# A change to a kernel

A Trainium2 kernel in raw Bass. Each change is traced through the code before it is run; then its result is given, and at the end why.

## The inputs

From the reference program:

~~~python
D_MODEL = 1024
BATCH = 1
SEQ = 256
DEPTH = 1
DEC_BATCH = 1
DEC_SEQ = 1024
PAST_LEN = 256
GRID_W = 64
N_HEADS = 8
HEAD_DIM = 64
V_DIM = 2 * HEAD_DIM
ATTN_WIDTH = N_HEADS * V_DIM
D_HYENA = D_MODEL // 2
HYENA_ORDER = 2
FILTER_EMB = 33
FILTER_HIDDEN = 64
D_FF = 4 * D_MODEL
ROPE_THETA = 10000.0
EPS = 1e-6
Q_BLOCK = 128
DECAY_TARGET = 1e-2
FAST_DECAY_PCT = 0.3
SLOW_DECAY_PCT = 1.5
Q_COLS = N_HEADS * 2 * HEAD_DIM
K_COLS = N_HEADS * 2 * HEAD_DIM
V_COLS = N_HEADS * V_DIM
HY_COLS = 3 * D_HYENA
GATE_COLS = 2 * D_MODEL
IN_COLS = Q_COLS + K_COLS + V_COLS + HY_COLS + GATE_COLS
SPLITS = (Q_COLS, Q_COLS + K_COLS, Q_COLS + K_COLS + V_COLS, Q_COLS + K_COLS + V_COLS + HY_COLS)
kernel_name = "diff_hyena_prefix_dit_step"
~~~

The reference program's inputs, by name, type and shape:

~~~text
x_prompt: float32 [1, 256, 1024]
x_sample: float32 [1, 1024, 1024]
cache_k: float32 [1, 1, 256, 8, 2, 64]
cache_v: float32 [1, 1, 256, 8, 128]
c: float32 [1, 1024]
c_ctx: float32 [1024]
w_ada: float32 [1, 1024, 6144]
b_ada: float32 [1, 6144]
norm1_g: float32 [1, 1024]
norm2_g: float32 [1, 1024]
w_in: float32 [1, 1024, 6656]
lam_q1: float32 [1, 64]
lam_k1: float32 [1, 64]
lam_q2: float32 [1, 64]
lam_k2: float32 [1, 64]
attn_subln_g: float32 [1, 128]
conv_w: float32 [1, 3, 1536]
conv_b: float32 [1, 1536]
filt_w1: float32 [1, 33, 64]
filt_b1: float32 [1, 64]
filt_w2: float32 [1, 64, 64]
filt_b2: float32 [1, 64]
filt_w3: float32 [1, 64, 2048]
filt_freq: float32 [1, 64]
hy_bias: float32 [1, 2, 512]
w_br_attn: float32 [1, 1024, 1024]
w_br_hy: float32 [1, 512, 1024]
w_out: float32 [1, 1024, 1024]
w_up: float32 [1, 1024, 4096]
w_down: float32 [1, 4096, 1024]
final_g: float32 [1024]
~~~

## The kernel

This version passes the check below. Parts that the changes do not touch are left out, as marked.

~~~python
from contextlib import ExitStack, contextmanager
import math
import numpy as np
import concourse.bass as bass
from concourse import mybir
F32 = mybir.dt.float32
F32R = mybir.dt.float32r
ALU = mybir.AluOpType
ACT = mybir.ActivationFunctionType
AX = mybir.AxisListType
P = 128
D = 1024
KD = D // P
CTX, LAT, PAST = 256, 1024, 256
T = CTX + LAT
# ... lines 16 to 30 left out
FIRST_ADA = 2 * KD
# ... lines 32 to 36 left out
    def sb(self, name, shape, dt=F32):
        return self.ctx.enter_context(self.nc.sbuf_tensor(f"{self.name}_{name}", shape, dt))
    def bank(self, name):
        return self.ctx.enter_context(self.nc.psum_tensor(f"{self.name}_{name}", [P, 512], F32))
    def sem(self, name):
        self.sems.append(self.nc.alloc_semaphore(name=f"{self.name}_{name}"))
        return self.sems[-1]
# ... lines 44 to 57 left out
def stage_consts(nc, g):
    LAM_INIT = 0.8 - 0.6 * math.exp(0.0)
    with stage(nc, "cst") as st:
        loaded, cleared, made, sig, done, lam_mm, lam_e = (
            st.sem(n) for n in ("loaded", "cleared", "made", "sig", "done", "lam_mm", "lam_e"))
        raw = st.sb("cond", [P, KD, 2])
# ... lines 64 to 67 left out
        bank = st.bank("b")
# ... lines 69 to 95 left out
        def _(dve):
            n = [0]
            def step(ins):
# ... lines 99 to 158 left out
        st.sem(n) for n in ("squared", "summed", "token_sums", "var_done", "std_done", "rstd_done", "diag_done",
                            "spread", "xn_done", "hf_done", "hi_done", "lo_done"))
# ... lines 161 to 189 left out
        mm = pe.matmul(b.p_sum[:, t:t + 1], b.acc[:, t * P:(t + 1) * P], g.ones[:, 0:1], start=True, stop=True)
    mm.then_inc(b.token_sums, 1)
    pe.wait_ge(b.diag_done, 1)
    for c, (at, n) in enumerate(CHUNKS):
# ... lines 194 to 202 left out
        for c, (at, n) in enumerate(CHUNKS):
# ... lines 204 to 206 left out
        for s, (at, n) in enumerate(SEGS):
# ... lines 208 to 221 left out
def products(pe, out, w_hi, w_lo, x_hi, x_lo, first, last):
    pe.matmul(out, w_hi, x_hi, start=first, stop=False)
    pe.matmul(out, w_hi, x_lo, start=False, stop=False)
    return pe.matmul(out, w_lo, x_hi, start=False, stop=last)
def stage_project(nc, g, h_hi, h_lo):
# ... lines 227 to 229 left out
    with stage(nc, "prj") as st:
        raw = [st.sb(f"raw{s}", [P, KD, P]) for s in range(2)]
# ... lines 232 to 236 left out
        bank = [st.bank(f"b{i}") for i in range(BANKS)]
# ... lines 238 to 241 left out
        raw_in = [st.sem(f"raw_in{s}") for s in range(2)]
# ... lines 243 to 249 left out
        def _(sp):
            def load(n, s):
                sp.dma_start(raw[s][:], g.d["w_proj"][n]).then_inc(raw_in[s], 16)
            def load_ada(n, s):
                sp.dma_start(wa[s][:], g.d["w_adaT"][n]).then_inc(wa_in[s], 16)
            def store(n, s):
                sp.wait_ge(evac, n * NC + NC + BANKS)
                sp.dma_start(g.projT[n], ob[s][:]).then_inc(stored[s], 16)
# ... lines 258 to 344 left out
def stage_values(nc, g, h_hi, h_lo):
    NB = D // 512
# ... lines 347 to 349 left out
    with stage(nc, "val") as st:
        raw = [st.sb(f"raw{j}", [P, KD // 2, 512]) for j in range(2)]
# ... lines 352 to 354 left out
        bank = [st.bank(f"b{i}") for i in range(4)]
        raw_in = [st.sem(f"raw_in{j}") for j in range(2)]
# ... lines 357 to 365 left out
        def _(sp):
            def load(n, j):
                rows = slice(j * (KD // 2), (j + 1) * (KD // 2))
                sp.dma_start(raw[j][:], g.d["w_v"][n, :, rows, :]).then_inc(raw_in[j], 16)
# ... lines 370 to 487 left out
def stage_attention(nc, g, o_all, l0_all):
    with stage(nc, "att") as st:
# ... lines 490 to 496 left out
        q_hi, q_lo = ([st.sb(f"q{x}{s}", [P, T], F32R) for s in range(2)] for x in ("hi", "lo"))
        k_hi, k_lo = ([st.sb(f"k{x}{s}", [P, KEYS], F32R) for s in range(2)] for x in ("hi", "lo"))
# ... lines 499 to 636 left out
        def _(act):
# ... lines 638 to 645 left out
            def move(i, u, r):
# ... lines 647 to 650 left out
                act.activation(aT[u % 2][:, at:at + nb], bank_a[:, 0:nb * P], ACT.Copy).then_inc(moved_a, 1)
            def split_head(i, s, first):
# ... lines 653 to 655 left out
                act.activation(q_hi[s][:], q_raw[s][:], ACT.Copy).then_inc(split, 1)
                act.wait_ge(rotated, 2 * (2 * i + s) + 2)
                act.activation(k_hi[s][:], k_raw[s][:], ACT.Copy).then_inc(split, 1)
            def output(i, u):
                act.wait_ge(pv, i * PAIR + u + 1)
                act.activation(o_all[:, bass.ds(i * PAIR + u, 1), :].rearrange("p u e -> p (u e)"), bank_b[:, 0:VD],
                               ACT.Copy).then_inc(o_out, 1)
# ... lines 663 to 686 left out
        def _(dve):
# ... lines 688 to 730 left out
            dve.tensor_tensor(q_lo[0][:], q_raw[0][:], q_hi[0][:], ALU.subtract).then_inc(q0_split, 1)
# ... lines 732 to 737 left out
def stage_attn_norm(nc, g, o_all, l0_all):
# ... lines 739 to 742 left out
    with stage(nc, "an") as st:
# ... lines 744 to 747 left out
        squared, summed, small, stdd, scaled, turned, out = (
            st.sem(n) for n in ("squared", "summed", "small", "stdd", "scaled", "turned", "out"))
# ... lines 750 to 774 left out
        def _(dve):
# ... lines 776 to 786 left out
            for n in range(N):
                m = dve.tensor_scalar(o_all[:, n], o_all[:, n], scale[:, n:n + 1], VD ** 0.5, ALU.mult, ALU.mult)
                if n % G == G - 1:
                    m.then_inc(scaled, 1)
        @block.tensor
        def _(pe):
            for n in range(NG):
                pe.wait_ge(scaled, n + 1)
# ... lines 795 to 797 left out
                    mm = pe.transpose(banks[n % 4][:, j * P:(j + 1) * P], o_all[:, n * G + j], g.ident[:])
                mm.then_inc(turned, 1)
LAT_FT, CTX_FT = LAT // P, CTX // P
FTILES = LAT_FT + CTX_FT
# ... lines 802 to 807 stand in the diff
FWD_U = 2 * LAT_FT + 1
INV_U = 4 * HALF_T[0] + 1
TWO_PI_HI = 6.28125
TWO_PI_LO = 2 * math.pi - TWO_PI_HI
ROUND = 1.5 * 2.0 ** 23
PI_F = 3.1415925
def even_tile(j):
    return j < LAT_FT // 2 if j < LAT_FT else j - LAT_FT < CTX_FT // 2
# ... lines 816 to 819 left out
def stage_filter_net(nc, g, h_hi, h_lo, w3_hi, w3_lo):
# ... lines 821 to 823 left out
    with stage(nc, "net") as st:
# ... lines 825 to 829 left out
        bank = [st.bank(f"b{i}") for i in range(len(MLP_CH))]
        loaded, mlp_mm, mlp, hs, w3s, fix = (st.sem(x) for x in ("loaded", "mlp_mm", "mlp", "hs", "w3s", "fix"))
        block = st.block()
        @block.sync
        def _(sp):
            for dst, src in ((emb[:], g.d["emb"]), (w1[:], g.d["filt_w1"]), (w2[:], g.d["filt_w2"]),
                             (vec[:], g.d["filt_vec"]), (w3[:], g.d["filt_w3"])):
                sp.dma_start(dst, src).then_inc(loaded, 16)
        @block.tensor
        def _(pe):
            pe.wait_ge(loaded, 16 * LOADS)
# ... lines 841 to 848 left out
        def _(act):
            act.wait_ge(loaded, 16 * LOADS)
            act.activation(w3_hi[:], w3[:], ACT.Copy).then_inc(w3s, 1)
# ... lines 852 to 855 left out
            act.activation(h_hi[:], h[:], ACT.Copy).then_inc(hs, 1)
        @block.gpsimd
        def _(pool):
            pool.wait_ge(w3s, 1)
            pool.tensor_tensor(w3_lo[:], w3[:], w3_hi[:], ALU.subtract).then_inc(w3s, 1)
            pool.wait_ge(w3s, 2)
        @block.vector
        def _(dve):
            dve.wait_ge(loaded, 16 * LOADS)
# ... lines 865 to 884 left out
            dve.tensor_tensor(h_lo[:], h[:], h_hi[:], ALU.subtract).then_inc(hs, 1)
            dve.wait_ge(hs, 2)
def stage_filters(nc, g, h_hi, h_lo, w3_hi, w3_lo):
    NB = 3
    UN = filter_units()
    with stage(nc, "flt") as st:
        decay = st.sb("decay", [P, 2 * HT, CH])
        wf = st.sb("wf", [P, FTILES])
        cb = st.sb("cb", [P, 2, CH])
        t = st.sb("t", [P, 4, CH])
        eo = [st.sb(f"eo{s}", [P, 5, CH]) for s in range(2)]
        wa = [st.sb(f"wa{s}", [P, KD, P]) for s in range(2)]
        pm = st.bank("mod")[:, 0:FIRST_ADA * 2].rearrange("p (u s) -> p u s", s=2)
# ... lines 898 to 915 stand in the diff
        EARLY = {8: 0, 15: 1}
        ADA_BY_PAIR = [2, 2, 2, 2, 2, 0, 0, 2, 2, 2]
        assert sum(ADA_BY_PAIR) == FIRST_ADA
        PAIRS = HALF_T[0] + HALF_T[1]
# ... lines 920 to 942 left out
        def _(sp):
            def load_ada(n):
                if n >= 2:
                    sp.wait_ge(ada_mm, n - 1)
                sp.dma_start(wa[n % 2][:], g.d["w_ada"][n]).then_inc(ada_in[n % 2], 16)
            first_order = sum(ADA_BY_PAIR[:PAIRS])
            sp.dma_start(decay[:], g.d["decay"]).then_inc(loaded, 16)
# ... lines 950 to 970 stand in the diff
                for n in range(sum(ADA_BY_PAIR[:k]), sum(ADA_BY_PAIR[:k + 1])):
                    pe.wait_ge(ada_in[n % 2], 16 * (n // 2 + 1))
                    for kk in range(KD):
                        mm = pe.matmul(pm[:, n, :], wa[n % 2][:, kk], g.silu[:, kk], start=(kk == 0),
                                       stop=(kk == KD - 1))
                    mm.then_inc(ada_mm, 1)
            def taps_of(o, p):
                k = o * PAIRS + p
                if k:
                    pe.wait_ge(mixed, k)
                for i in range(4):
                    tile = 2 * p + i // 2
                    mm = products(pe, bank[i][:], h_hi[:, tile * P:(tile + 1) * P], h_lo[:, tile * P:(tile + 1) * P],
                                  w3_hi[:, i % 2, o], w3_lo[:, i % 2, o], True, True)
                mm.then_inc(taps, 1)
            for o in range(2):
                for p in range(len(EARLY) if o else 0, PAIRS):
                    taps_of(o, p)
                    modulation(o * PAIRS + p)
                for u, (j, c) in enumerate(UN):
# ... lines 991 to 1013 stand in the diff
                if k:
                    act.wait_ge(mixed, k)
                for i in range(2):
                    a = act.activation(cb[:, i], bank[2 * i + 1][:], ACT.Copy)
                a.then_inc(copied, 1)
            def split(o, p):
                k = o * PAIRS + p
                act.wait_ge(made, k + 1)
                for i, x in enumerate(slots(p)):
                    act.activation(x_hi[:, x], eo[k % 2][:, i], ACT.Copy).then_inc(split_hi, 1)
            for o in range(2):
                if o:
                    act.wait_ge(spec_mm, len(UN))
                    split(1, 0)
                else:
                    copy(0, 0)
                for p in range(o, PAIRS):
# ... lines 1031 to 1042 stand in the diff
                pool.dma_start(g.spec[o, j, :, c, :], ob[m % OB][:]).then_inc(stored[m % OB], 16)
            for o in range(2):
                for p in range(PAIRS):
                    for i, x in enumerate(slots(p)):
                        pool.wait_ge(split_hi, o * SLOTS[PAIRS] + SLOTS[p] + i + 1)
                        pool.tensor_tensor(x_lo[:, x], eo[(o * PAIRS + p) % 2][:, i], x_hi[:, x], ALU.subtract
# ... lines 1049 to 1061 stand in the diff
        def _(dve):
            dve.wait_ge(loaded, 16 * LOADS)
            done = [0]
            def step(ins):
                ins.then_inc(step_done, 1)
                done[0] += 1
                dve.wait_ge(step_done, done[0])
            def pair(o, p):
                k = o * PAIRS + p
                eo_k = eo[k % 2]
                if k >= 2:
                    dve.wait_ge(split_lo, slots_before(k - 1))
                dve.wait_ge(copied, k + 1)
# ... lines 1075 to 1077 left out
                a.then_inc(mixed, 1)
                dve.wait_ge(mixed, k + 1)
# ... lines 1080 to 1095 left out
                dve.sem_inc(made, 1)
            for o in range(2):
                for p in range(len(EARLY) if o else 0, PAIRS):
                    pair(o, p)
                for u, (j, c) in enumerate(UN):
# ... lines 1101 to 1103 left out
                    dve.wait_ge(spec_mm, m + 1)
                    if m >= OB:
                        dve.wait_ge(stored[m % OB], 16 * (m // OB))
                    dve.tensor_scalar(ob[m % OB][:], bank[4 + m % NB][:], wf[:, j:j + 1], None, ALU.mult
                                      ).then_inc(scaled, 1)
            dve.wait_ge(ada_mm, FIRST_ADA)
            for s in range(2):
                a = dve.tensor_tensor(g.mod[:, 0:FIRST_ADA, s], pm[:, :, s], g.bada[:, 0:FIRST_ADA], ALU.add)
            a.then_inc(mod_done, 1)
            dve.wait_ge(mod_done, 1)
# ... lines 1114 to 1123 left out
def stage_turn(nc, g, z):
    with stage(nc, "tu") as st:
        conv = st.sb("conv", [P, 2 * CHT, T])
        x1 = st.sb("x1", [P, 2, HT, CH])
        bank = [st.bank(f"b{i}") for i in range(4)]
# ... lines 1129 to 1133 left out
        def _(sp):
# ... lines 1135 to 1140 left out
            sp.wait_ge(x1_out, 16 * HT)
# ... lines 1142 to 1154 left out
        def _(act):
            for n, (src, tile, mirror) in enumerate(JOBS):
                act.wait_ge(turned, n + 1)
                dst = x1[:, mirror, tile] if src else z[mirror][:, tile]
                act.activation(dst, bank[n % 4][:], ACT.Copy).then_inc(moved, 1)
# ... lines 1160 to 1162 left out
NU = FWD_U + INV_U
def runs_after_unit(m):
    o, u = divmod(m, NU)
    if u < FWD_U - 1:
        n = u + 1
    elif u == FWD_U - 1:
        n = FWD_RUNS
    elif u < NU - 1:
        n = FWD_RUNS + u - FWD_U + 1
# ... lines 1172 to 1201 stand in the diff
        def spectra(j):
# ... lines 1203 to 1218 stand in the diff
                for j in range(FTILES):
                    if j in (0, LAT_FT):
                        pe.wait_ge(fold_lo, o * HT + (HT if j else HALF_T[0]))
                    n = o * FTILES + j
                    if n >= 2:
                        pe.wait_ge(fwd_read, n - 1)
                    for c in range(2):
                        hi, lo = (e_hi, e_lo) if even_tile(j) == (c == 0) else (o_hi, o_lo)
                        if j < LAT_FT:
                            unit, at, tiles = 2 * j + c, 0, range(HALF_T[0])
# ... lines 1229 to 1238 stand in the diff
                    if n >= 2:
                        pe.wait_ge(q_read, n - 1)
                    for q in range(2):
                        for half in range(2):
                            hi, lo = (gs_hi, gs_lo) if half else (gc_hi, gc_lo)
                            odd = half ^ q
                            if i < HALF_T[0]:
                                unit, at = FWD_U + 4 * i + 2 * q + half, 0
                                tiles = range(LAT_FT // 2 * odd, LAT_FT // 2 * (odd + 1))
# ... lines 1248 to 1268 stand in the diff
                act.activation(o_hi[:, n % HT], scr[n % 2][:, 1], ACT.Copy).then_inc(fold_hi, 1)
            def split_product(n):
                j = n % FTILES
# ... lines 1272 to 1302 stand in the diff
                    act.activation(p_sb[n % 2][:], bank[4 + 2 * (n % 2)][:], ACT.Copy).then_inc(p_copied, 1)
                if o == 0:
                    split_fold(2 * HT - 1)
        @block.gpsimd
        def _(pool):
            def load_spec(n):
                o, j = divmod(n, FTILES)
                if n >= 2:
                    pool.wait_ge(fwd_read, n - 1)
                pool.dma_start(spec[n % 2][:, 0:spectra(j)], g.spec[o, j, :, 0:spectra(j), :]
# ... lines 1313 to 1330 stand in the diff
                    pool.wait_ge(bias_in, 16)
                pool.wait_ge(g_lo, 2 * (o + 1) * FTILES)
                for i in range(HT):
                    n = o * HT + i
                    if i >= 2:
# ... lines 1336 to 1346 stand in the diff
            def step(ins):
                ins.then_inc(step_sem, 1)
                n_steps[0] += 1
                dve.wait_ge(step_sem, n_steps[0])
            def fold(n):
                if n >= 2:
                    dve.wait_ge(fold_lo, n - 1)
# ... lines 1354 to 1375 stand in the diff
                    w, sp_, c, s = scr[n % 2], spec[n % 2], bank[2 * (n % 2)], bank[2 * (n % 2) + 1]
                    dve.wait_ge(runs, o * RUNS + 2 * j + 2)
                    dve.wait_ge(spec_in[n % 2], 16 * (n // 2 + 1))
                    if n >= 2:
                        dve.wait_ge(g_lo, 2 * n - 2)
                    dve.tensor_tensor(w[:, 0], c[:], sp_[:, 0], ALU.mult)
                    dve.tensor_tensor(w[:, 1], s[:], sp_[:, 1], ALU.mult)
                    dve.tensor_tensor(w[:, 2], s[:], sp_[:, SPEC - 1 if spectra(j) == SPEC else 0], ALU.mult)
                    dve.tensor_tensor(w[:, 3], c[:], sp_[:, 1], ALU.mult).then_inc(fwd_read, 1)
# ... lines 1385 to 1398 stand in the diff
                        dve.wait_ge(gate_in[i % 2], 16 * (i // 2 + 1))
                    dve.tensor_tensor(z[0][:, i], p_sb[n % 2][:], q[:], ALU.add)
                    dve.tensor_tensor(z[1][:, i], p_sb[n % 2][:], q[:], ALU.subtract).then_inc(q_read, 1)
                    dve.wait_ge(q_read, n + 1)
                    for h in range(2):
                        a = dve.tensor_tensor(z[h][:, i], z[h][:, i], scr[n % 2][:, 2 + h], ALU.add)
                    if o == 0:
                        step(a)
                        for h in range(2):
                            a = dve.tensor_tensor(z[h][:, i], z[h][:, i], gate[i % 2][:, h], ALU.mult)
                    a.then_inc(zdone, 1)
# ... lines 1410 to 1417 stand in the diff
        x2 = st.sb("x2", [P, CHT, T])
        o = st.sb("o", [P, CHT, T])
        bank = [st.bank(f"b{i}") for i in range(4)]
        x_in, turned, gated, stored = (st.sem(x) for x in ("x_in", "turned", "gated", "stored"))
        LAT_JOBS = 2 * HALF_T[0]
# ... lines 1423 to 1450 left out
def stage_merge(nc, g):
    K = HEADS + CHT
    with stage(nc, "mg") as st:
        o_raw = [st.sb(f"oraw{s}", [P, T]) for s in range(RAW)]
        o_hi, o_lo = (st.sb(x, [P, K, T], F32R) for x in ("ohi", "olo"))
        raw = [st.sb(f"raw{s}", [P, K, P]) for s in range(2)]
# ... lines 1457 to 1459 left out
        bank = [[st.bank(f"{x}{c}") for c in range(NC)] for x in "ah"]
        raw_in, gate_in, stored = ([st.sem(f"{n}{s}") for s in range(2)] for n in ("raw_in", "gate_in", "stored"))
        o_in = [st.sem(f"o_in{s}") for s in range(RAW)]
        hi_done, lo_done, o_h, o_l, sig, mm, gated, summed = (
            st.sem(x) for x in ("hi_done", "lo_done", "oh_h", "oh_l", "sig", "mm", "gated", "summed"))
        block = st.block()
        @block.sync
        def _(sp):
            def load_w(n, s):
                sp.dma_start(raw[s][:], g.d["w_br"][n]).then_inc(raw_in[s], 16)
# ... lines 1470 to 1494 left out
        def _(act):
            def weights(n):
                s = n % 2
                act.wait_ge(raw_in[s], 16 * (n // 2 + 1))
                if n >= 2:
                    act.wait_ge(mm, NC * (n - 1))
                act.activation(w_hi[s][:], raw[s][:], ACT.Copy).then_inc(hi_done, 1)
# ... lines 1502 to 1506 left out
            for k in range(K):
                act.wait_ge(o_in[k % RAW], 16 * (k // RAW + 1))
                act.activation(o_hi[:, k], o_raw[k % RAW][:], ACT.Copy).then_inc(o_h, 1)
# ... lines 1510 to 1516 left out
        def _(pool):
            def weights(n):
                pool.wait_ge(hi_done, n + 1)
                pool.tensor_tensor(w_lo[n % 2][:], raw[n % 2][:], w_hi[n % 2][:], ALU.subtract).then_inc(lo_done, 1)
# ... lines 1521 to 1545 left out
        def _(dve):
            dve.wait_ge(hi_done, 1)
            dve.tensor_tensor(w_lo[0][:], raw[0][:], w_hi[0][:], ALU.subtract).then_inc(lo_done, 1)
            for k in range(K):
                dve.wait_ge(o_h, k + 1)
                dve.tensor_tensor(o_lo[:, k], o_raw[k % RAW][:], o_hi[:, k], ALU.subtract).then_inc(o_l, 1)
# ... lines 1552 to 1559 left out
def stage_out(nc, g, x1):
    with stage(nc, "ou") as st:
        m_raw = [st.sb(f"mraw{s}", [P, T]) for s in range(RAW)]
        m_hi, m_lo = (st.sb(x, [P, KD, T], F32R) for x in ("mhi", "mlo"))
        raw = [st.sb(f"raw{s}", [P, KD, P]) for s in range(2)]
        w_hi = [st.sb(f"whi{s}", [P, KD, P], F32R) for s in range(2)]
        w_lo = [st.sb(f"wlo{s}", [P, KD, P], F32R) for s in range(2)]
        bank = [st.bank(f"b{i}") for i in range(BANKS)]
        raw_in = [st.sem(f"raw_in{s}") for s in range(2)]
        m_in = [st.sem(f"m_in{s}") for s in range(RAW)]
        x_in, hi_done, lo_done, m_h, m_l, mm, added = (
            st.sem(x) for x in ("x_in", "hi_done", "lo_done", "m_h", "m_l", "mm", "added"))
# ... lines 1572 to 1658 left out
def stage_mlp(nc, g, x1, h_hi, h_lo):
    GT = 4
# ... lines 1661 to 1669 left out
    with stage(nc, "ml") as st:
        raw = [st.sb(f"raw{s}", [P, KD, P]) for s in range(2)]
# ... lines 1672 to 1676 left out
        bank = [st.bank(f"b{i}") for i in range(BANKS)]
        raw_in = [st.sem(f"raw_in{s}") for s in range(2)]
        hi_done, lo_done, mm, relu, squared, u_h, u_l, added = (
            st.sem(x) for x in ("hi_done", "lo_done", "mm", "relu", "squared", "u_h", "u_l", "added"))
        block = st.block()
        @block.sync
        def _(sp):
            def load(n, s):
                sp.dma_start(raw[s][:], g.d["w_mlp"][n]).then_inc(raw_in[s], 16)
# ... lines 1686 to 1741 left out
        def _(pe):
# ... lines 1743 to 1749 left out
            with pe.Fori(0, GROUPS) as i:
                for k in range(U):
                    s = k % 2
                    pe.wait_ge(lo_done, i * U + k + 1)
                    for n in range(1 if k < UP_U else PER_DOWN):
                        for c, (at, m) in enumerate(CHUNKS):
                            o = k * NC + c if k < UP_U else UP_O + ((k - UP_U) * PER_DOWN + n) * NC + c
                            free(i, o)
                            if k < UP_U:
                                ops = [(kk, h_hi[:, kk, at:at + m], h_lo[:, kk, at:at + m]) for kk in range(KD)]
                            else:
                                if k == UP_U and n == 0:
                                    pe.wait_ge(u_l, i * UP_O + (UP_U - 1) * NC + c + 1)
                                ops = [(n * GT + kk, u_hi[:, kk, at:at + m], u_lo[:, kk, at:at + m])
# ... lines 1764 to 1795 left out
def stage_final(nc, g, x1):
    with stage(nc, "fi") as st:
        nrm = norm_buffers(st)
        scaled, stored = st.sem("scaled"), st.sem("stored")
        block = st.block()
        @block.sync
        def _(sp):
            for k in range(KD):
                sp.wait_ge(scaled, k + 1)
# ... lines 1805 to 1813 left out
        def _(dve):
            norm_sum_dve(dve, g, nrm)
            dve.wait_ge(nrm.spread, 1)
            for k in range(KD):
# ... lines 1818 to 1821 left out
                m.then_inc(scaled, 1)
# ... lines 1823 to 1853 left out
            h_hi = hs.sb("hi", [P, KD, T], F32R)
            h_lo = hs.sb("lo", [P, KD, T], F32R)
# ... lines 1856 to 1873 left out
                h_hi = hs.sb("hi", [P, KD, T], F32R)
                h_lo = hs.sb("lo", [P, KD, T], F32R)
# ... lines 1876 to 1886 left out
    return np.ascontiguousarray(np.stack([u, d], axis=1)).reshape(-1, P, KD, P)
def head_order(w):
    return w.reshape(w.shape[:-1] + (-1, 2, 2, 16)).swapaxes(-3, -2).reshape(w.shape)
def rope_tables():
# ... lines 1891 to 1899 left out
    return {n: a.astype(np.float32) for n, a in t.items()}
# ... lines 1901 to 1904 left out
    return np.concatenate([even, np.arange(1, L, 2)])
def filter_times(L):
    if L == CTX:
        return np.arange(L)
# ... lines 1909 to 1914 stand in the diff
def filter_tables():
    out = []
    for j, c in filter_units():
        L, jj = (LAT, j) if j < LAT_FT else (CTX, j - LAT_FT)
        f = frequencies(L)[jj * P:(jj + 1) * P].astype(np.float64)
        t = np.arange(L // 2 if L == LAT else L, dtype=np.float64)
        ang = math.pi * t[:, None] * f[None, :] / L
        a = np.sin(ang) if c == 1 else np.cos(ang)
        if L == LAT and even_tile(j) and c != 1:
            a[0] = 1.0
        if L == LAT and not even_tile(j) and c == 1:
            a[0] = np.sin(math.pi * f / 2)
        if c == 2:
            a[:, 0] = np.where(t % 2 == 0, 1.0, -1.0)
        out.append(table_tiles(a))
    return np.stack(out).astype(np.float32)
def hyena_tables():
    def cs(L, times, freqs, sine):
        ang = math.pi * (times[:, None] + 0.5) * freqs[None, :] / L
        a = np.sin(ang) if sine else np.cos(ang)
        if sine and freqs[0] == 0:
            a[:, 0] = np.sin(math.pi * (times + 0.5))
        return a
    fl, fc = frequencies(LAT).astype(np.float64), frequencies(CTX).astype(np.float64)
    tl, tc = np.arange(LAT // 2, dtype=np.float64), np.arange(CTX // 2, dtype=np.float64)
    out = [table_tiles(cs(LAT, tl, fl[j * P:(j + 1) * P], c)) for j in range(LAT_FT) for c in range(2)]
    out.append(np.stack([cs(CTX, tc, fc[j * P:(j + 1) * P], c) for j in range(CTX_FT) for c in range(2)], axis=1))
    half = LAT // 2
    for i in range(HALF_T[0]):
        for q in range(2):
            for sine in range(2):
                odd = sine ^ q
                out.append(table_tiles(cs(LAT, tl[i * P:(i + 1) * P], fl[half * odd:half * (odd + 1)], sine).T))
    out.append(np.stack([cs(CTX, tc, fc[P * (s ^ q):P * (s ^ q) + P], s).T for q in range(2) for s in range(2)],
                        axis=1))
    return np.stack(out).astype(np.float32)
def filter_rows():
    embs, decays = [], []
    bands = (EMB - 1) // 2
    deltas = np.linspace(math.log(1e-2) / 0.3, math.log(1e-2) / 1.5, CH, dtype=np.float32).astype(np.float64)
    for L in (LAT, CTX):
        k = filter_times(L)
        t = np.linspace(0.0, 1.0, L, dtype=np.float32).astype(np.float64)[k]
        w = (np.float32(2.0 * math.pi) * np.arange(L, dtype=np.float32) / np.float32(L)).astype(np.float64)[k]
        f = np.linspace(1e-4, bands - 1, bands, dtype=np.float32).astype(np.float64)
        embs.append(np.concatenate([t[None], np.cos(f[:, None] * w), -np.sin(f[:, None] * w)]))
        decays.append(np.exp(-t[:, None] * np.abs(deltas)))
    wf = np.concatenate([np.full((P, LAT_FT), 1.0 / LAT), np.full((P, CTX_FT), 1.0 / CTX)], axis=1)
    wf[0, 0] *= 0.5
    wf[0, LAT_FT] *= 0.5
    decay = np.concatenate(decays).reshape(-1, P, CH).transpose(1, 0, 2)
    return {n: np.ascontiguousarray(a, dtype=np.float32)
            for n, a in (("emb", np.concatenate(embs, axis=1)), ("decay", decay), ("wf", wf))}
def lay_out(i):
# ... lines 1969 to 1971 left out
    a = {
# ... lines 1973 to 1976 left out
        "w_ada": units(i["w_ada"][0][:, :FIRST_ADA * P]),
        "w_adaT": np.ascontiguousarray(i["w_ada"][0][:, FIRST_ADA * P:].T).reshape(-1, P, D),
        "cond_rows": np.ascontiguousarray(np.broadcast_to(np.stack([i["c_ctx"], i["c"][0]]), (P, 2, D))),
        "w_proj": units(np.concatenate([head_order(w_in[:, :k_end]), w_in[:, v_end:]], axis=1)),
        **rope_tables(),
        "cache_kT": np.ascontiguousarray(head_order(i["cache_k"][0, 0]).reshape(PAST, HEADS, P).transpose(1, 2, 0)),
        "cache_v": np.ascontiguousarray(i["cache_v"][0, 0].reshape(PAST // P, P, HEADS, VD).transpose(2, 1, 0, 3)),
        "lam": np.concatenate([i["lam_q1"], i["lam_q2"], i["lam_k1"], i["lam_k2"]], axis=1),
# ... lines 1985 to 1991 stand in the diff
        "hy_bias": np.ascontiguousarray(np.broadcast_to(i["hy_bias"][0], (P, 2, CH))),
        "conv": np.ascontiguousarray(np.stack([*i["conv_w"][0], i["conv_b"][0]]).reshape(4, 3 * CHT, P)
                                     .transpose(2, 1, 0)),
        "subln": np.ascontiguousarray(i["attn_subln_g"].reshape(P, 1)),
        "w_v": np.ascontiguousarray(w_in[:, k_end:v_end].reshape(KD, P, D // 512, 512).transpose(2, 1, 0, 3)),
# ... lines 1997 to 2016 left out
~~~

## The check

Each version is built for the chip and then run in the instruction-level simulator with its race detector on. The run must end, and the outputs must be finite and agree with the reference within bounds. A version can fail by a data race, a semaphore race, a deadlock, NaN or inf, wrong values, a read of memory that it has not written, or a refusal by the build. The simulator fills memory that was never written with NaN and refuses most reads of bytes that still belong to an earlier tile.

## Change 1, to the kernel above

~~~diff
--- before.py
+++ after.py
@@ -802,6 +802,7 @@
 HALF_T = [LAT // 2 // P, CTX // 2 // P]
 HT = sum(HALF_T)
 KU = 4
+TAB_SLOTS = 5
 SPEC = 3
 FILT_LAT_U, FILT_CTX_U = 2 * LAT_FT + 1, 2 * CTX_FT + 1
 N_FILT_U = FILT_LAT_U + FILT_CTX_U
@@ -898,18 +899,15 @@
         NL = 4 * HALF_T[0] + 1
         NX = 4 * HALF_T[1]
         x_hi, x_lo = st.sb("xhi", [P, NL + NX, CH], F32R), st.sb("xlo", [P, NL + NX, CH], F32R)
-        raw = [st.sb(f"raw{s}", [P, KU, P]) for s in range(2)]
-        t_hi = [st.sb(f"thi{s}", [P, KU, P], F32R) for s in range(2)]
-        t_lo = [st.sb(f"tlo{s}", [P, KU, P], F32R) for s in range(2)]
+        tab = [st.sb(f"tab{s}", [P, 2, KU, P], F32R) for s in range(TAB_SLOTS)]
         OB = 4
         ob = [st.sb(f"ob{s}", [P, CH]) for s in range(OB)]
         bank = [st.bank(f"b{i}") for i in range(4 + NB)]
-        (loaded, taps, copied, mixed, split_hi, split_lo, tab_hi, tab_lo, spec_mm, scaled, step_done, made, ada_mm,
-         mod_done) = (st.sem(x) for x in (
-            "loaded", "taps", "copied", "mixed", "split_hi", "split_lo", "tab_hi", "tab_lo", "spec_mm", "scaled",
-            "step_done", "made", "ada_mm", "mod_done"))
+        (loaded, taps, copied, mixed, split_hi, split_lo, spec_mm, scaled, step_done, made, ada_mm, mod_done) = (
+            st.sem(x) for x in ("loaded", "taps", "copied", "mixed", "split_hi", "split_lo", "spec_mm", "scaled",
+                                "step_done", "made", "ada_mm", "mod_done"))
         ada_in = [st.sem(f"ada_in{s}") for s in range(2)]
-        raw_in = [st.sem(f"raw_in{s}") for s in range(2)]
+        tab_in = [st.sem(f"tab_in{s}") for s in range(TAB_SLOTS)]
         stored = [st.sem(f"stored{s}") for s in range(OB)]
         block = st.block()
         LOADS = 2
@@ -950,21 +948,11 @@
             sp.dma_start(wf[:], g.d["wf"]).then_inc(loaded, 16)
             for n in range(2):
                 load_ada(n)
-            total = 2 * len(UN)
-            for m in range(2):
-                sp.dma_start(raw[m][:], g.d["filt_tab"][m]).then_inc(raw_in[m], 16)
             for n in range(2, first_order):
                 load_ada(n)
-            for m in range(total):
-                if m == len(UN) - 2:
-                    for n in range(first_order, first_order + 2):
-                        load_ada(n)
-                if m == len(UN):
-                    for n in range(first_order + 2, FIRST_ADA):
-                        load_ada(n)
-                if m + 2 < total:
-                    sp.wait_ge(tab_lo, m + 1)
-                    sp.dma_start(raw[m % 2][:], g.d["filt_tab"][(m + 2) % len(UN)]).then_inc(raw_in[m % 2], 16)
+            sp.wait_ge(spec_mm, len(UN) - 2)
+            for n in range(first_order, FIRST_ADA):
+                load_ada(n)
         @block.tensor
         def _(pe):
             def modulation(k):
@@ -991,23 +979,19 @@
                     m = o * len(UN) + u
                     if o == 0 and u in EARLY:
                         taps_of(1, EARLY[u])
-                    pe.wait_ge(tab_lo, m + 1)
+                    pe.wait_ge(tab_in[m % TAB_SLOTS], 16 * (m // TAB_SLOTS + 1))
+                    t_hi, t_lo = (tab[m % TAB_SLOTS][:, h] for h in range(2))
                     if u == 0:
                         pe.wait_ge(split_lo, (o + 1) * SLOTS[PAIRS])
                     if m >= NB:
                         pe.wait_ge(scaled, m - NB + 1)
                     ops = operands(j, c)
                     for k, x in enumerate(ops):
-                        mm = products(pe, bank[4 + m % NB][:], t_hi[m % 2][:, k], t_lo[m % 2][:, k], x_hi[:, x],
-                                      x_lo[:, x], k == 0, k == len(ops) - 1)
+                        mm = products(pe, bank[4 + m % NB][:], t_hi[:, k], t_lo[:, k], x_hi[:, x], x_lo[:, x], k == 0,
+                                      k == len(ops) - 1)
                     mm.then_inc(spec_mm, 1)
         @block.scalar
         def _(act):
-            def table(m):
-                act.wait_ge(raw_in[m % 2], 16 * (m // 2 + 1))
-                if m >= 2:
-                    act.wait_ge(spec_mm, m - 1)
-                act.activation(t_hi[m % 2][:], raw[m % 2][:], ACT.Copy).then_inc(tab_hi, 1)
             def copy(o, p):
                 k = o * PAIRS + p
                 act.wait_ge(taps, k + 1)
@@ -1031,12 +1015,16 @@
                     if p + 1 < PAIRS and not (o and p + 1 < len(EARLY)):
                         copy(o, p + 1)
                     split(o, p)
-                for u in range(len(UN)):
-                    if o == 0 and u in EARLY:
+                for u in EARLY:
+                    if o == 0:
                         copy(1, EARLY[u])
-                    table(o * len(UN) + u)
         @block.gpsimd
         def _(pool):
+            total = 2 * len(UN)
+            def load_table(m):
+                pool.dma_start(tab[m % TAB_SLOTS][:], g.d["filt_tab"][m % len(UN)]).then_inc(tab_in[m % TAB_SLOTS], 16)
+            for m in range(TAB_SLOTS):
+                load_table(m)
             def store(m):
                 pool.wait_ge(scaled, m + 1)
                 o, (j, c) = m // len(UN), UN[m % len(UN)]
@@ -1049,13 +1037,10 @@
                                            ).then_inc(split_lo, 1)
                 for u in range(len(UN)):
                     m = o * len(UN) + u
-                    if m >= 2:
-                        store(m - 2)
-                    pool.wait_ge(tab_hi, m + 1)
-                    pool.tensor_tensor(t_lo[m % 2][:], raw[m % 2][:], t_hi[m % 2][:], ALU.subtract
-                                       ).then_inc(tab_lo, 1)
-            for m in range(2 * len(UN) - 2, 2 * len(UN)):
-                store(m)
+                    pool.wait_ge(spec_mm, m + 1)
+                    if m + TAB_SLOTS < total:
+                        load_table(m + TAB_SLOTS)
+                    store(m)
             for s in range(OB):
                 pool.wait_ge(stored[s], 16 * (2 * len(UN) // OB))
         @block.vector
@@ -1172,30 +1157,32 @@
     else:
         n = RUNS
     return o * RUNS + n
-def next_units(o, j=None, tile=None):
+def units_before(o, j=None, tile=None):
     if j is not None:
-        u = [2 * j, 2 * j + 1] if j < LAT_FT else [FWD_U - 1] if j == FTILES - 1 else []
+        u = [] if j in (0, FTILES - 1) else [2 * j - 2, 2 * j - 1]
+    elif tile == 0:
+        u = [FWD_U - 1]
     else:
-        u = [FWD_U + 4 * tile + k for k in range(4)] if tile < HALF_T[0] else [NU - 1]
-    return [m for m in (o * NU + x + 2 for x in u) if m < 2 * NU]
+        u = [FWD_U + 4 * tile - 4 + k for k in range(4)] if tile <= HALF_T[0] else []
+    if j == 0 and o:
+        u = [NU - 1 - NU]
+    return [o * NU + x for x in u]
 def stage_hyena(nc, g, z):
     with stage(nc, "hy") as st:
         e_hi, e_lo, o_hi, o_lo = (st.sb(x, [P, HT, CH], F32R) for x in ("ehi", "elo", "ohi", "olo"))
         gc_hi, gc_lo, gs_hi, gs_lo = (st.sb(x, [P, FTILES, CH], F32R) for x in ("gchi", "gclo", "gshi", "gslo"))
-        raw = [st.sb(f"raw{s}", [P, KU, P]) for s in range(2)]
-        t_hi = [st.sb(f"thi{s}", [P, KU, P], F32R) for s in range(2)]
-        t_lo = [st.sb(f"tlo{s}", [P, KU, P], F32R) for s in range(2)]
+        tab = [st.sb(f"tab{s}", [P, 2, KU, P], F32R) for s in range(TAB_SLOTS)]
         spec = [st.sb(f"spec{s}", [P, SPEC, CH]) for s in range(2)]
         scr = [st.sb(f"scr{s}", [P, 4, CH]) for s in range(2)]
         gate = [st.sb(f"gate{s}", [P, 2, CH]) for s in range(2)]
         p_sb = [st.sb(f"p{s}", [P, CH]) for s in range(2)]
         bias = st.sb("bias_b", [P, 2, CH])
         bank = [st.bank(f"b{i}") for i in range(8)]
-        names = ("bias_in", "runs", "tab_hi", "tab_lo", "folded", "fold_hi", "fold_lo", "fwd_read", "g_ready", "g_hi",
-                 "g_lo", "biased", "p_copied", "q_read", "zdone", "step")
-        (bias_in, runs, tab_hi, tab_lo, folded, fold_hi, fold_lo, fwd_read, g_ready, g_hi, g_lo, biased, p_copied,
-         q_read, zdone, step_sem) = (st.sem(x) for x in names)
-        raw_in = [st.sem(f"raw_in{s}") for s in range(2)]
+        names = ("bias_in", "runs", "folded", "fold_hi", "fold_lo", "fwd_read", "g_ready", "g_hi", "g_lo", "biased",
+                 "p_copied", "q_read", "zdone", "step")
+        (bias_in, runs, folded, fold_hi, fold_lo, fwd_read, g_ready, g_hi, g_lo, biased, p_copied, q_read, zdone,
+         step_sem) = (st.sem(x) for x in names)
+        tab_in = [st.sem(f"tab_in{s}") for s in range(TAB_SLOTS)]
         spec_in = [st.sem(f"spec_in{s}") for s in range(2)]
         gate_in = [st.sem(f"gate_in{s}") for s in range(2)]
         block = st.block()
@@ -1203,16 +1190,7 @@
             return SPEC if j in (0, LAT_FT) else 2
         @block.sync
         def _(sp):
-            def load(m):
-                sp.dma_start(raw[m % 2][:], g.d["hy_tab"][m % NU]).then_inc(raw_in[m % 2], 16)
             sp.dma_start(bias[:], g.d["hy_bias"]).then_inc(bias_in, 16)
-            for m in range(2):
-                load(m)
-            for o in range(2):
-                for m in [m for j in range(FTILES) for m in next_units(o, j=j)] + [
-                        m for i in range(HT) for m in next_units(o, tile=i)]:
-                    sp.wait_ge(tab_lo, m - 1)
-                    load(m)
         @block.tensor
         def _(pe):
             for o in range(2):
@@ -1229,10 +1207,11 @@
                         else:
                             unit, at, tiles = FWD_U - 1, 2 * (j - LAT_FT) + c, range(HALF_T[0], HT)
                         m = o * NU + unit
-                        pe.wait_ge(tab_lo, m + 1)
+                        pe.wait_ge(tab_in[m % TAB_SLOTS], 16 * (m // TAB_SLOTS + 1))
+                        t_hi, t_lo = (tab[m % TAB_SLOTS][:, h] for h in range(2))
                         for k, tile in enumerate(tiles):
-                            mm = products(pe, bank[2 * (n % 2) + c][:], t_hi[m % 2][:, at + k], t_lo[m % 2][:, at + k],
-                                          hi[:, tile], lo[:, tile], k == 0, k == len(tiles) - 1)
+                            mm = products(pe, bank[2 * (n % 2) + c][:], t_hi[:, at + k], t_lo[:, at + k], hi[:, tile],
+                                          lo[:, tile], k == 0, k == len(tiles) - 1)
                         mm.then_inc(runs, 1)
                 for i in range(HT):
                     n = o * HT + i
@@ -1248,21 +1227,17 @@
                             else:
                                 unit, at, tiles = NU - 1, 2 * q + half, range(LAT_FT + odd, LAT_FT + odd + 1)
                             m = o * NU + unit
-                            pe.wait_ge(tab_lo, m + 1)
+                            pe.wait_ge(tab_in[m % TAB_SLOTS], 16 * (m // TAB_SLOTS + 1))
+                            t_hi, t_lo = (tab[m % TAB_SLOTS][:, h] for h in range(2))
                             if q == 0 and half == 0 and i in (0, HALF_T[0]):
                                 pe.wait_ge(g_lo, 2 * (o * FTILES + (FTILES if i else LAT_FT)))
                             for k, tile in enumerate(tiles):
-                                mm = products(pe, bank[4 + 2 * (n % 2) + q][:], t_hi[m % 2][:, at + k],
-                                              t_lo[m % 2][:, at + k], hi[:, tile], lo[:, tile],
-                                              half == 0 and k == 0, half == 1 and k == len(tiles) - 1)
+                                mm = products(pe, bank[4 + 2 * (n % 2) + q][:], t_hi[:, at + k], t_lo[:, at + k],
+                                              hi[:, tile], lo[:, tile], half == 0 and k == 0,
+                                              half == 1 and k == len(tiles) - 1)
                             mm.then_inc(runs, 1)
         @block.scalar
         def _(act):
-            def table(m):
-                act.wait_ge(raw_in[m % 2], 16 * (m // 2 + 1))
-                if m >= 2:
-                    act.wait_ge(runs, runs_after_unit(m - 2))
-                act.activation(t_hi[m % 2][:], raw[m % 2][:], ACT.Copy).then_inc(tab_hi, 1)
             def split_fold(n):
                 act.wait_ge(folded, n + 1)
                 act.activation(e_hi[:, n % HT], scr[n % 2][:, 0], ACT.Copy).then_inc(fold_hi, 1)
@@ -1272,31 +1247,15 @@
                 act.wait_ge(g_ready, n + 1)
                 act.activation(gc_hi[:, j], scr[n % 2][:, 0], ACT.Copy).then_inc(g_hi, 1)
                 act.activation(gs_hi[:, j], scr[n % 2][:, 2], ACT.Copy).then_inc(g_hi, 1)
-            for i in range(2):
-                split_fold(i)
-            for m in range(2):
-                table(m)
-            for i in range(2, HT):
+            for i in range(HT):
                 split_fold(i)
             for o in range(2):
                 for j in range(FTILES):
-                    ahead = next_units(o, j=j)
-                    for m in ahead[:1]:
-                        table(m)
-                    if j:
-                        split_product(o * FTILES + j - 1)
-                    for m in ahead[1:]:
-                        table(m)
-                split_product((o + 1) * FTILES - 1)
+                    split_product(o * FTILES + j)
                 for i in range(HT):
-                    ahead = next_units(o, tile=i)
-                    if i < HT - 1:
-                        table(ahead.pop(0))
+                    n = o * HT + i
                     if o == 0 and i:
                         split_fold(HT + i - 1)
-                    for m in ahead:
-                        table(m)
-                    n = o * HT + i
                     act.wait_ge(runs, o * RUNS + FWD_RUNS + 4 * (i + 1))
                     if n >= 2:
                         act.wait_ge(q_read, n - 1)
@@ -1313,18 +1272,35 @@
                                ).then_inc(spec_in[n % 2], 16)
             def load_gate(i):
                 pool.dma_start(gate[i % 2][:], g.x1t[i]).then_inc(gate_in[i % 2], 16)
-            def table(m):
-                pool.wait_ge(tab_hi, m + 1)
-                pool.tensor_tensor(t_lo[m % 2][:], raw[m % 2][:], t_hi[m % 2][:], ALU.subtract).then_inc(tab_lo, 1)
+            def fold_low(n):
+                pool.wait_ge(fold_hi, 2 * n + 2)
+                pool.tensor_tensor(e_lo[:, n % HT], scr[n % 2][:, 0], e_hi[:, n % HT], ALU.subtract)
+                pool.tensor_tensor(o_lo[:, n % HT], scr[n % 2][:, 1], o_hi[:, n % HT], ALU.subtract
+                                   ).then_inc(fold_lo, 1)
+            def product_low(n):
+                j = n % FTILES
+                pool.wait_ge(g_hi, 2 * n + 2)
+                pool.tensor_tensor(gc_lo[:, j], scr[n % 2][:, 0], gc_hi[:, j], ALU.subtract).then_inc(g_lo, 1)
+                pool.tensor_tensor(gs_lo[:, j], scr[n % 2][:, 2], gs_hi[:, j], ALU.subtract).then_inc(g_lo, 1)
+            def load_table(m):
+                if m < 2 * NU:
+                    if m >= TAB_SLOTS:
+                        pool.wait_ge(runs, runs_after_unit(m - TAB_SLOTS))
+                    pool.dma_start(tab[m % TAB_SLOTS][:], g.d["hy_tab"][m % NU]).then_inc(tab_in[m % TAB_SLOTS], 16)
+            for m in range(2):
+                load_table(m)
             for m in range(2):
                 load_spec(m)
                 load_gate(m)
-            for m in range(2):
-                table(m)
+            for m in range(2, TAB_SLOTS):
+                load_table(m)
+            for i in range(HT):
+                fold_low(i)
             for o in range(2):
                 for j in range(FTILES):
-                    for m in next_units(o, j=j):
-                        table(m)
+                    for m in units_before(o, j=j):
+                        load_table(m + TAB_SLOTS)
+                    product_low(o * FTILES + j)
                     if o * FTILES + j + 2 < 2 * FTILES:
                         load_spec(o * FTILES + j + 2)
                 if o == 0:
@@ -1336,11 +1312,15 @@
                         pool.wait_ge(zdone, n - 1)
                         if o == 0:
                             load_gate(i)
+                    for m in units_before(o, tile=i):
+                        load_table(m + TAB_SLOTS)
                     for h in range(2):
                         m = pool.tensor_tensor(scr[n % 2][:, 2 + h], z[h][:, i], bias[:, o], ALU.mult)
                     m.then_inc(biased, 1)
-                    for m in next_units(o, tile=i):
-                        table(m)
+                    if o == 0 and i:
+                        fold_low(HT + i - 1)
+                if o == 0:
+                    fold_low(2 * HT - 1)
         @block.vector
         def _(dve):
             n_steps = [0]
@@ -1354,22 +1334,8 @@
                 i = n % HT
                 dve.tensor_tensor(scr[n % 2][:, 0], z[0][:, i], z[1][:, i], ALU.add)
                 dve.tensor_tensor(scr[n % 2][:, 1], z[0][:, i], z[1][:, i], ALU.subtract).then_inc(folded, 1)
-            def fold_low(n):
-                dve.wait_ge(fold_hi, 2 * n + 2)
-                dve.tensor_tensor(e_lo[:, n % HT], scr[n % 2][:, 0], e_hi[:, n % HT], ALU.subtract)
-                dve.tensor_tensor(o_lo[:, n % HT], scr[n % 2][:, 1], o_hi[:, n % HT], ALU.subtract
-                                  ).then_inc(fold_lo, 1)
-            def product_low(n):
-                j = n % FTILES
-                dve.wait_ge(g_hi, 2 * n + 2)
-                dve.tensor_tensor(gc_lo[:, j], scr[n % 2][:, 0], gc_hi[:, j], ALU.subtract).then_inc(g_lo, 1)
-                dve.tensor_tensor(gs_lo[:, j], scr[n % 2][:, 2], gs_hi[:, j], ALU.subtract).then_inc(g_lo, 1)
             for i in range(HT):
                 fold(i)
-                if i:
-                    fold_low(i - 1)
-            fold_low(HT - 1)
-            dve.wait_ge(fold_lo, HT)
             for o in range(2):
                 for j in range(FTILES):
                     n = o * FTILES + j
@@ -1385,14 +1351,9 @@
                     dve.wait_ge(fwd_read, n + 1)
                     dve.tensor_tensor(w[:, 0], w[:, 0], w[:, 1], ALU.subtract)
                     dve.tensor_tensor(w[:, 2], w[:, 2], w[:, 3], ALU.add).then_inc(g_ready, 1)
-                    if j:
-                        product_low(n - 1)
-                product_low((o + 1) * FTILES - 1)
                 for i in range(HT):
                     n = o * HT + i
                     q = bank[4 + 2 * (n % 2) + 1]
-                    if o == 0 and i:
-                        fold_low(HT + i - 1)
                     dve.wait_ge(p_copied, n + 1)
                     dve.wait_ge(biased, n + 1)
                     if o == 0:
@@ -1410,8 +1371,6 @@
                     dve.wait_ge(zdone, n + 1)
                     if o == 0:
                         fold(HT + i)
-                if o == 0:
-                    fold_low(2 * HT - 1)
 def stage_hyena_out(nc, g, z):
     JOBS = [(m, tile) for tile in range(HT) for m in range(2)]
     with stage(nc, "ho") as st:
@@ -1909,6 +1868,13 @@
     F, M = np.arange(L // 2), L - np.arange(L // 2)
     M[0] = L // 2
     return np.stack([F.reshape(-1, P), M.reshape(-1, P)], axis=1).reshape(-1)
+def rounded(a):
+    b = a.view(np.uint32)
+    return ((b + 0x7FF + ((b >> 12) & 1)) & np.uint32(0xFFFFF000)).view(np.float32)
+def two_parts(a):
+    a = np.ascontiguousarray(a, dtype=np.float32)
+    hi = rounded(a)
+    return np.ascontiguousarray(np.stack([hi, rounded(a - hi)], axis=2))
 def table_tiles(a):
     t = a.reshape(-1, P, P).transpose(1, 0, 2)
     return np.concatenate([t, np.zeros((P, KU - t.shape[1], P))], axis=1)
@@ -1985,7 +1951,7 @@
         "w_br": units(np.concatenate([i["w_br_hy"][0], i["w_br_attn"][0]], axis=0)),
         "w_out": units(i["w_out"][0]),
         "w_mlp": mlp_units(i["w_up"][0], i["w_down"][0]),
-        **filter_rows(), "filt_tab": filter_tables(), "hy_tab": hyena_tables(),
+        **filter_rows(), "filt_tab": two_parts(filter_tables()), "hy_tab": two_parts(hyena_tables()),
         "filt_w1": i["filt_w1"][0], "filt_w2": i["filt_w2"][0],
         "filt_vec": np.ascontiguousarray(np.stack([i["filt_b1"][0], i["filt_b2"][0], i["filt_freq"][0]], axis=1)),
         "filt_w3": i["filt_w3"][0].reshape(HID, 2, 2, CH),
~~~

### Trace

1. Hunks in order.
- Constant `TAB_SLOTS = 5`.
- stage_filters: `raw`, `t_hi`, `t_lo` (2 slots each) become five `tab` tiles `[P, 2, KU, P]` F32R; `tab_hi`, `tab_lo`, `raw_in` go, `tab_in[5]` comes.
- SP: table loads go; the late w_ada loads wait on `spec_mm`.
- PE: waits on `tab_in`, reads `tab` halves.
- ACT: `table` goes; `for u in EARLY` copies.
- Pool: issues table DMAs, waits `spec_mm`, stores.
- `next_units` becomes `units_before`.
- stage_hyena: the same tile swap; SP loads go; PE waits change; ACT order simplifies; Pool takes `fold_low`, `product_low`, `load_table`; DVE loses both lows and `dve.wait_ge(fold_lo, HT)`.
- Host: `rounded`, `two_parts`, tables wrapped.

2. Space. Filters: old raw+t_hi+t_lo = 6 tiles of 4*128*4 = 2048 B = 12 KiB; new 5*4096 = 20 KiB, growth 8 KiB. Known filter buffers: decay has 2*HT = 10 tiles of CH = 512 (`D_HYENA`) = 20 KiB; x_hi, x_lo have NL+NX = 17+4 = 21 rows of 2 KiB, 42 KiB each, 84; cb 4, t 8, eo 20, wa 8, ob 8, tab 20: about 172 KiB plus tensors held outside (w3, h, g, unseen).
h_hi, h_lo are [.., 1280] = 5 KiB each = 10; w3_hi, w3_lo of 2*2*512*4 = 8 KiB each = 16. That makes about 198 KiB, before g.mod, g.bada, ident, ones, silu (silu small, ident 0.5 KiB). The usable size is about 208 KiB, so the remainder must stay under about 10 KiB; the g tensors are not printed in full. Hyena: e/o four tiles of HT=5 * 2 KiB = 40; gc/gs four of FTILES=10 rows = 80; spec 12, scr 16, gate 8, p 4, bias 4, tab 20 = 184; z is two of 5 rows = 20 KiB. That is 204 KiB plus g.

3. The hyena sum is close, so it is taken in bytes. e,o: 4*10240 = 40960. gc,gs: 4*20480 = 81920. tab: 5*4096 = 20480. spec: 2*6144 = 12288. scr: 2*8192 = 16384. gate: 2*4096 = 8192. p: 4096. bias: 4096. Sum 188416. z: two of 5*2048 = 20480, total 208896. The limit of about 208 KiB leaves about 3,900 B for g (ident 512, mod, bada, silu, lam and so on).
Is g under that? ident 512, ones perhaps 512, mod 6*8*2*4 = 384 if all groups are held, bada 192, silu 64; the subln and lam pieces are small. That is under 2 KiB by the printed names, though the allocations are left out. The total cannot be closed; the figure of about 208 KiB is itself approximate. It fits on the printed facts.

4. Operands. DMA from `g.d["filt_tab"]` into F32R `tab`. Issued on Pool. The Trainium skill, on DMA, says a float32r destination casts and a cast is tied to SWDGE, the GpSimd queue. The load is on `pool`, so it is legal there. Host shape: `table_tiles` returns [P, KU, P]; the stack gives [U, P, KU, P]; `np.stack([...], axis=2)` gives [U, P, 2, KU, P]; `[m % len(UN)]` is [P,2,KU,P], matching `tab`. `t_hi = tab[..][:, h]` then `[:, k]` is [P, P]. For hyena the `np.stack` over mixed lists has unit shape [P,4,P] in all cases: the context stack has axis 1 of 2*2 = 4. Good.

5. `rounded`. `b + 0x7FF + ((b>>12)&1)` masked with 0xFFFFF000 keeps 11 fraction bits, nearest even. uint32 arithmetic with Python ints stays uint32. `a.view` requires contiguity only for item-size changes; `a - hi` is contiguous. Negative values add to magnitude; no overflow for finite values at most about 1. hi is 12 significant bits, lo a rounded residue; hi+lo carries about 24 bits, as before. If the cast rounds again to the same width nothing changes.

6. Filters Pool. `load_table(m)` for m=0..4 with no waits: fresh slots. Then both `o` loops: `split_hi` waits, x_lo, then u: `pool.wait_ge(spec_mm, m + 1)`, reload slot m%5 with m+5, then `store(m)`. Slot reuse: unit m's matmuls finished, since `spec_mm` rides on the last product. PE waits `tab_in[m%5] >= 16*(m//5+1)`; at m=5: slot 0, 32, reached only after load 5; load 5 is issued after spec_mm>=1, itself after load 0 landed, so one load is in flight per semaphore. len(UN): N_FILT_U = 17+5 = 22 with total 44, unless `filter_units` differs. Last load m+5=43 at m=38. Closes.

7. Does the later Pool schedule deadlock? Previously the store trailed by two. `store(m)` waits `scaled >= m+1`; DVE scaling of m waits `spec_mm >= m+1` and `stored[m%4] >= 16*(m//4)`; Pool issued store m-4 earlier. PE for m waits `scaled >= m-2`. At u=8, PE runs `taps_of(1, 0)` with k=5, waiting `mixed >= 5`, met by order 0. It writes banks 0..3; ACT `copy(1,0)` follows. Taps at u=15 (k=6) waits `mixed>=6`, from DVE `pair(1,0)`; DVE's unseen lines 1101 to 1103 presumably do EARLY pairs within the u loop. `pair` waits `copied >= 6`: ACT must have copied (1,0).
ACT order: after the o=0 pairs, `for u in EARLY: if o == 0: copy(1, EARLY[u])` gives copy(1,0), then copy(1,1) waiting `taps >= 7`, produced by PE at u=15. Then o=1: `act.wait_ge(spec_mm, 22)`, split(1,0). PE up to 22 does not need ACT splits beyond that. DVE `pair(1,0)` waits `split_lo >= slots_before(4)`: Pool's split_lo of order 0, done. `pair(1,1)` at k=6 waits slots_before(5), order 0. eo parity: k=5 uses eo[1], k=6 eo[0], both split by then. Good.

8. Does split(1,0) overwrite x_hi while PE reads? The wait on `spec_mm` for 22 covers it. Pool's x_lo for o=1 follows its own `spec_mm >= 22` wait and `split_hi`. `for p in range(o, PAIRS)` with o=1: `copy` for p+1>=2, split(1,1). Fine. Was `copied` ordering with the removed `table` calls needed? `copy` waits `taps`, and `if k: act.wait_ge(mixed, k)` guards cb. Kept.

9. w_ada. SP waits `spec_mm >= 20`, then load_ada(10..15). ADA_BY_PAIR[:5] sums to 10, FIRST_ADA 16. `load_ada(10)` waits `ada_mm >= 9`; fine. PE's modulation for pairs 7..9 waits `ada_in`, in the o=1 taps loop, after spec_mm 22. wa has two slots and ada_mm advances with PE; modulation(7) needs n=10,11; SP loads 12 after ada_mm 11. Fine. First loop n=2..9 now precedes; PE modulation in o=0 does not need table loads. No cycle.

10. Hyena units. LAT_FT 8, FTILES 10, FWD_U 17, INV_U 4*4+1 = 17, NU 34, HALF_T [4,1], HT 5. Runs: FWD_RUNS 20, inverse 20, RUNS 40 by the code's counts. `units_before(0,j=1)` = [0,1]; j=8 gives [14,15]; j=9 gives []; tile 0 gives [16]; tile 1 gives 17..20; tile 4 (`tile <= HALF_T[0]`) gives 29..32; o=1, j=0: `u = [NU-1-NU] = [-1]`, so 34-1 = 33. All units 0..33 once and in order. For o=1 they continue 34..; loads m+5 run 5..38.., in order. `load_table` skips m>=68. It waits `runs >= runs_after_unit(m-5)`, i.e. for the freed unit. `runs_after_unit(16)` = FWD_RUNS = 20, as the context unit serves j=8,9; unit 15 gives 16; unit 17 gives 21; the last gives 40. Right.

11. Deadlock over Pool order. At Pool j=1, wait runs>=1,2 (PE on j=0), then `product_low(1)`. PE needs units in advance: PE at j=2 uses units 4,5; unit 5 is issued at Pool j=1, after product_low(0) and load_spec(2). product_low(0) needs g_hi, from DVE g_ready 0, from runs 2 and spec 0. Met. `load_spec(2)` waits `fwd_read >= 1`, met. At j=8: units 14,15 done, load 19,20. PE j=8 and 9 use unit 16, issued at unit 11, j=6. Then fwd_read, g chain; product_low(9). Before the tiles Pool waits `g_lo >= 20`, own increments. Tile 0: unit 16 wait runs 20, loads 21.
PE tile 0 uses 17..20, loaded. PE tile 1 uses 21..24; 22..24 loads at tile 1 wait runs of units 17..19. Tile 1 in Pool comes after biased(0), with no zdone wait. At tile 2 `zdone >= 1` then units 21..24, after PE tile 1 which needs q_read for n>=2 only at PE tile 2. DVE tile 0 needs p_copied, biased(0), done. Tile 4: loads 34..37 after units 29..32. `fold_low(HT+i-1)` waits fold_hi, ACT `split_fold(HT+i-1)` waits folded from DVE fold after zdone(i-1).
DVE tile i-1 needs biased(i-1), incremented earlier on Pool, and units loaded through tile i-1: PE tile 3 uses 29..32; 32 is loaded at unit 27, in Pool tile 3, waiting runs of unit 27, a PE tile-2 unit. Fine. ACT at tile i: split_fold(HT+i-1) before p copy i; DVE fold does not need p(i). Good.

12. `fold(n)` for n>=2 waits `fold_lo >= n-1`, now from Pool. DVE's initial folds: fold(2) waits fold_lo 1; Pool reaches fold_low(0) after load_table(0..4), load_spec, load_gate, whose waits are nil for first slots. Pool fold_low(0) needs fold_hi 2, ACT split_fold(0). Progress.
Removed `dve.wait_ge(fold_lo, HT)`: DVE's first product writes `scr[0][:,0]` for n=0 with no `g_lo` wait (n<2). scr[0] was read by fold_low(4) on Pool (n=4, scr[0]) and scr[1] by fold_low(3). Is this ordered? DVE waits `runs >= 2`, PE at j=0 waits `fold_lo >= HALF_T[0]` = 4, not 5. So fold_low(4) and ACT's split_fold(4) reading scr[0] are not ordered by that with DVE's `w[:, 0]` write at n=0.

13. Can another line close it? DVE waits before n=0: `runs >= 2`, `spec_in`. PE's unit-0 and unit-1 chain depends on fold_lo 4, tab_in, both independent of fold_low(4). Fold 4 is the context tile; PE waits `fold_lo >= 5` only at j==LAT_FT. ACT's split_fold(4) waits folded 5 and is likewise unordered. So ACT and Pool read scr[0] columns 0,1 for fold 4 while DVE may overwrite column 0 at `dve.tensor_tensor(w[:, 0], c[:], sp_[:, 0], ALU.mult)`. DVE itself wrote fold 4. The old code held this with DVE's own fold_low(4) plus `dve.wait_ge(fold_lo, HT)`. Nothing on the printed lines now orders it.

14. Is the order-1 start also open? DVE n=10 waits `g_lo >= 18`: product_low(8) on Pool, which precedes fold_low(9) in issue. After o=0 tiles, fold_low(9) uses scr[1]; DVE n=10 writes scr[0], whose fold 8 is read by fold_low(8). Runs for o=1 waits fold_lo >= 5+4 = 9, covering fold 8. n=11 writes scr[1], read by fold 9; its g_lo>=20 wait is order 0's, so it is open there too. At j=1 PE waits fwd_read only.

15. Forecast. The tables, slot waits and Pool order hold; the spaces fit on printed facts, with a thin margin. The fault met first is DVE's n=0 product write to `scr[0][:, 0]` against Pool's `fold_low(4)` and ACT's `split_fold(4)` reads. PE's intervening matmuls make the timing usually harmless, yet no semaphore orders them, so a race detector should report it; the n=11 write against fold 9 follows the same form. A refusal over space in hyena ranks below.

Verdict before the run: it fails with a data race (chance of passing: 7 in 100).

### Result

The version failed with a data race.

~~~text
RaceCondition: Single-core race (core 0)
WRITE(hy_scr0) without proper synchronization with prior op READ(hy_scr0) which is Pool instruction #250, but this WRITE is only synchronized with Pool instructions through #249.
Prior Instruction I-4606 :  PL TensorTensor wait:S[hy_fold_hi]>=10 out=[dt.float32r@hy_elo_set+2048:[[2560, 128], [1, 512]]] in=[dt.float32@hy_scr0_set:[[2048, 128], [1, 512]], dt.float32r@hy_ehi_set+2048:[[2560, 128], [1, 512]]] op=AluOpType.subtract 
Current Instruction I-4894 : DVE TensorTensor wait:S[hy_spec_in0]>=16 out=[dt.float32@hy_scr0_set:[[2048, 128], [1, 512]]] in=[dt.float32@hy_b0_set:[[512, 128], [1, 512]], dt.float32@hy_spec0_set:[[1536, 128], [1, 512]]] op=AluOpType.mult 
~~~

## Trying a fix

Steps 12 and 13 found this: Pool #250, `fold_hi>=10`, is `fold_low(4)` reading `hy_scr0`; DVE I-4894 is the n=0 product write, synchronized only through #249. Step 14 names the order-1 twin on `scr[1]`. Waiting for all folds before each order's products closes both.

~~~diff
--- before.py
+++ after.py
@@ -1338,4 +1338,5 @@
                 fold(i)
             for o in range(2):
+                dve.wait_ge(fold_lo, (o + 1) * HT)
                 for j in range(FTILES):
                     n = o * FTILES + j
~~~

The counts 5 and 10 cover the Pool reads of folds 4 and 9, and through `fold_hi` the ACT reads. Pool reaches both counts without any later product: `fold_low(4)` precedes its order loop, and `fold_low(9)` needs only the last tile of order 0. No space is added and no cycle appears. The remaining risk is a fault the race hid, perhaps in values or in left-out lines; it weighs little. Chance of passing: 87 in 100.

The patched version passed the check.

The run confirms that no fault remains that the check reports; the patched version was not run on a chip. The patch cures the fault for both orders. It asks slightly more than needed at n = 10, whose `scr[0]` needs fold 8 and not fold 9. A wait for 10 just before the n = 11 product would serve as well. The order-1 wait was not tested alone.

## Why change 1 failed

The deciding rule is in the code and the message: a wait inherited through PE covers only the count that PE asked for. The Trainium skill's "The Big Picture" page calls the engines independent and synchronized only through semaphores. Before the change DVE ran the low folds itself and then waited for `HT` of them. On a chip, tile 4 of `e_lo` could be computed from overwritten data; whether the timing does so was not run.

The trace in hindsight. Steps 12 and 13 decided the case, and they hold.

The space doubts of steps 2 and 3 rested on left-out allocations; the version was built and simulated, which settles them. Step 7's EARLY pairs on DVE rested on left-out lines. The pass of the patched version answers the deadlock questions of steps 7, 9 and 11 in the simulator.

Step 14's second opening, n = 11 against `fold_low(9)`, follows from the printed code: the tables and the spectrum that n = 11 uses are issued on Pool before that fold. Its last sentence is wrong as written: PE at j = 1 waits for `tab_in` as well as `fwd_read`, but those table loads do not come after `fold_low(9)` either. It was not run alone. "Usually harmless" timing in step 15 is a guess.

To carry over. When the last reader of a scratch buffer moves from the engine that rewrites it to another, find a semaphore wait before each rewrite that covers that reader's last read of the bytes to be rewritten, and check that a wait inherited through a third engine counts far enough.
